# A change to a kernel

A Trainium2 kernel in raw Bass. Each change is traced through the code before it is run; then its result is given, and at the end why.

## The inputs

From the reference program:

~~~python
D_MODEL = 1024
BATCH = 1
SEQ = 512
DEPTH = 2
DEC_BATCH = 8
DEC_SEQ = 8
PAST_LEN = 2048
PAGE_SIZE = 128
N_MIXERS = 2
N_MLA_LAYERS = (DEPTH + N_MIXERS - 1) // N_MIXERS
N_SSM_LAYERS = DEPTH // N_MIXERS
N_HEADS = 16
D_NOPE = 64
D_ROPE = 32
D_V = 64
Q_LORA = 512
KV_LORA = 256
ROPE_THETA = 10000.0
Q_BLOCK = 128
D_IN_MLA = Q_LORA + KV_LORA + D_ROPE
GROUP_SIZE = 16
N_GROUPS = D_MODEL // GROUP_SIZE
STATE_DIM = 64
DT_MIN = 1e-3
DT_MAX = 1e-1
D_FF = 4 * D_MODEL
EPS = 1e-6
kernel_name = "hybrid_mla_s5_decoder_step"
~~~

The reference program's inputs, by name, type and shape:

~~~text
x_prompt: float32 [1, 512, 1024]
x_sample: float32 [8, 8, 1024]
cache_ckv: float32 [1, 160, 128, 256]
cache_kpe: float32 [1, 160, 128, 32]
state_ssm_re: float32 [1, 8, 64, 64]
state_ssm_im: float32 [1, 8, 64, 64]
page_table: int32 [8, 16]
norm_mix: float32 [2, 1024]
norm_mlp: float32 [2, 1024]
norm_final: float32 [1024]
mla_w_in: float32 [1, 1024, 800]
mla_q_norm: float32 [1, 512]
mla_kv_norm: float32 [1, 256]
mla_w_q_up: float32 [1, 512, 1536]
mla_w_kv_up: float32 [1, 256, 2048]
mla_w_o: float32 [1, 1024, 1024]
ssm_a_re: float32 [1, 64, 64]
ssm_a_im: float32 [1, 64, 64]
ssm_log_dt: float32 [1, 64]
ssm_b_re: float32 [1, 64, 64, 16]
ssm_b_im: float32 [1, 64, 64, 16]
ssm_c_re: float32 [1, 64, 16, 64]
ssm_c_im: float32 [1, 64, 16, 64]
ssm_d: float32 [1, 1024]
ssm_w_glu: float32 [1, 1024, 2048]
mlp_w1: float32 [2, 1024, 4096]
mlp_w2: float32 [2, 4096, 1024]
~~~

## The kernel

This version passes the check below. Parts that the changes do not touch are left out, as marked.

~~~python
from contextlib import ExitStack
import math
import concourse.bass as bass
from concourse import mybir
from concourse.alu_op_type import AluOpType as ALU
F32 = mybir.dt.float32
F32R = mybir.dt.float32r
BF16 = mybir.dt.bfloat16
I32 = mybir.dt.int32
ACT = mybir.ActivationFunctionType
AX = mybir.AxisListType
ds = bass.ds
P = 128
D = 1024
KT = D // P
SEQ, DEC_B, DEC_Q = 512, 8, 8
NS = DEC_B * DEC_Q
N = SEQ + NS
HALF = N // 2
HEADS, NOPE, ROPE, DV = 16, 64, 32, 64
QL_D, KV_D = 512, 256
HD = NOPE + ROPE
SCALE = HD ** -0.5
PAIRS = HEADS // 2
BLK = SEQ // P
PAGES, PAGE = 16, 128
# ... lines 27 to 33 left out
NC = N // T
PC = SEQ // T
SEG = 32
# ... lines 37 to 44 left out
HI, LO = 0, 1
# ... lines 46 to 49 left out
CREDIT = 1
class Tally:
    def __init__(self, sem):
        self.sem, self.n, self.i, self.stride, self.k = sem, 0, None, 0, 0
    def add(self, k=1):
# ... lines 55 to 62 left out
    def enter(self, i, stride):
        self.i, self.stride, self.k = i, stride, 0
    def leave(self, count):
        assert self.k == self.stride, (self.k, self.stride)
        self.n += count * self.stride
        self.i = None
def build(nc, I, O):
    ctx = ExitStack()
    with ctx:
        def sb(name, shape, dt=F32):
            return ctx.enter_context(nc.sbuf_tensor(name, shape, dt))
        def sem(name):
            return ctx.enter_context(nc.semaphore(name))
# ... lines 76 to 80 left out
        side, hR = sb_with_parts("side", [P, 2 * KT * N], [P, KT, 2, N], F32R)
# ... lines 82 to 88 left out
        ropeq = sb("ropeq", [P, N])
        ropek = sb("ropek", [P, N])
# ... lines 91 to 95 left out
        sq = sb("sq", [P, 2, N])
        kpR = sb("kpR", [P, N])
        acc = sb("acc", [P, N])
        rstd = sb("rstd", [P, N])
        tmpa = sb("tmpa", [P, 2, N])
# ... lines 101 to 105 left out
        def view(n):
            offset[0] += n
            assert offset[0] <= 18432, offset[0]
            return arena[:, offset[0] - n:offset[0]]
# ... lines 110 to 114 left out
        ckvT = view(2 * N).rearrange("p (r n) -> p r n", r=2)
        QL = view(2 * 1024).rearrange("p (r n) -> p r n", r=2)
        QPE = view(1024)
        OLT = view(2 * 1024).rearrange("p (r b n) -> p r b n", r=2, b=DEC_B)
        flat_c = view(2048)
        cq_tail = flat_z[:, offset[0] - HALF:offset[0]]
        CN = flat_c.rearrange("p (b n) -> p b n", b=DEC_B)
# ... lines 122 to 136 stand in the diff
        probT = view(2 * SEQ).rearrange("p (a t n) -> p a t n", a=2, t=BLK)
        offset[0] = mark - 1024
        SW = PAST + DEC_Q
        KP3 = cut_view(PAGES * 3 * ROPE).rearrange("p (g z n) -> p g z n", g=PAGES, z=3)
# ... lines 141 to 145 left out
        S = view(2 * SW).rearrange("p (a n) -> p a n", a=2)
# ... lines 147 to 154 left out
        KP0 = wraw[:, 1, :, :].rearrange("p k n -> p (k n)").rearrange("p (g n) -> p g n", n=ROPE)
# ... lines 156 to 181 left out
        view = in_arena
        U = flat_h.rearrange("p (g c) -> p g c", g=GROUPS)
        X = view(SEGS * GP * 2 * SEG).rearrange("p (s q a j) -> p s q a j", s=SEGS, a=2, j=SEG)
# ... lines 185 to 197 left out
        bank01 = ctx.enter_context(nc.psum_tensor("bank01", [P, 2, 512], F32))
        bank23 = ctx.enter_context(nc.psum_tensor("bank23", [P, 2, 512], F32))
        bank45 = ctx.enter_context(nc.psum_tensor("bank45", [P, 2, 512], F32))
        bank67 = ctx.enter_context(nc.psum_tensor("bank67", [P, 2, 512], F32))
# ... lines 202 to 208 stand in the diff
        HDR = nc.dram_tensor("s5_input", (D, T, NC), F32, kind="Internal").ap()
        ones_set = sem("ones_set")
        waited = sem("waited")
        const_in = sem("const_in")
# ... lines 213 to 231 left out
        var_ready = sem("var_ready")
        rstd_ready = sem("rstd_ready")
        h_ready = sem("h_ready")
# ... lines 235 to 238 left out
        pstep = sem("pstep")
# ... lines 240 to 252 stand in the diff
        kp3_hi, kp3_sb, new_hi, new_sb, qh_ready = (sem("kp3_hi"), sem("kp3_sb"), sem("new_hi"), sem("new_sb"),
# ... lines 254 to 263 left out
        y_made, yt_done, yt_sb, ca_made, kd_done, kd_sb = (sem("y_made"), sem("yt_done"), sem("yt_sb"),
                                                           sem("ca_made"), sem("kd_done"), sem("kd_sb"))
# ... lines 266 to 290 left out
        H_CKV, H_MIX1 = 0, 2
# ... lines 292 to 297 left out
        def halves(t):
            return t.rearrange("p (a n) -> p a n", a=2)
# ... lines 300 to 308 left out
        w_qup = I["mla_w_q_up"][0].rearrange("(k p) n -> p k n", p=P)
# ... lines 310 to 316 left out
        def apart(eng):
            eng.sem_inc(waited, 1)
# ... lines 319 to 324 left out
        def physical(eng, i, par, g):
            at = i * (2 * PAGES) + (par * PAGES + g)
# ... lines 327 to 334 stand in the diff
            def load_block(n, src, slot=None):
                slot = n % RAW if slot is None else slot
# ... lines 337 to 344 left out
            for half in range(2):
                cols = slice(half * (D // 2), (half + 1) * (D // 2))
# ... lines 347 to 356 left out
            sp.dma_start(ropek[64:128, :], I["c_ropek"]).then_inc(const_in, 16)
            sp.dma_start(ropeq[64:128, :], I["c_ropeq"]).then_inc(const_in, 16)
# ... lines 359 to 365 stand in the diff
            sp.wait_ge(w_lo, 3)
            c0 = QL_D + KV_D
# ... lines 368 to 381 stand in the diff
                    apart(sp)
                for a in range(2):
                    sp.dma_start(CSD[:, a, ds(c * QC, QC), :],
                                 CA[:, a, :, 1:9, :].rearrange("p q k o -> p q (k o)")).then_inc(cs_out, 16)
                sp.wait_ge(yt_sb, c + 1 + CREDIT)
                if not isinstance(c, int):
                    apart(sp)
                sp.dma_start(BSTD[:, ds(c * QC, QC), :, :], bstc[:, :, :, :]).then_inc(bs_out, 16)
                sp.wait_ge(kd_sb, c + 1 + CREDIT)
                if not isinstance(c, int):
                    apart(sp)
                for r in range(T):
                    s = T - 1 - r
                    sp.dma_start(KD[GS * r:GS * r + GS, ds(c * 8, 8), :].rearrange("i g n -> g i n"),
# ... lines 396 to 404 stand in the diff
                    dst = pages[:, 0, g, :] if isinstance(g, int) else\
# ... lines 406 to 418 stand in the diff
            def load_pages(i, par):
                at = [physical(sp, i, par, g) for g in range(PAGES)]
# ... lines 421 to 499 left out
        def _(pool):
# ... lines 501 to 507 left out
            def rest_of_weights(p):
                pool.wait_ge(wq_hi, p + 1)
                if not isinstance(p, int):
                    apart(pool)
                for h in range(2):
                    for to, at, n in ((0, 0, HD), (96, 80, 16), (112, 64, 16)):
                        pool.tensor_tensor(wqL[:, :, h, to:to + n], wq_raw[h][:, :, at:at + n],
                                           wqH[:, :, h, to:to + n].bitcast(F32), ALU.subtract).then_inc(wq_lo, 1)
# ... lines 516 to 522 left out
            for j, (x, y) in enumerate(((0, 0), (1, 1), (0, 1), (1, 0))):
                pool.tensor_tensor(tw(j), f(x), Bn[:, y, :, :], ALU.mult).then_inc(pstep, 1)
            pool.wait_ge(pstep, 4)
# ... lines 526 to 536 stand in the diff
                        .unsqueeze(3).to_broadcast(shape)
                    tv = lambda j: tp[:, j, 0:QC * n * GS].rearrange("p (z a b) -> p z a b", a=n, b=GS)
                    b = [t.unsqueeze(2).to_broadcast(shape) for t in (b_re, b_im)]
# ... lines 540 to 542 left out
                pool.wait_ge(ca_made, p * 2 + CREDIT)
# ... lines 544 to 557 left out
                apart(pool)
                pool.wait_ge(cs_out, p * 32 + CREDIT)
# ... lines 560 to 573 stand in the diff
                    apart(pool)
# ... lines 575 to 635 left out
        def _(pe):
            for s in (t_done, pv_done, sc_done, dt_done, ov_done, olt_done, uk_done, yt_done, kd_done):
                pe.sem_inc(s, CREDIT)
            def transpose(out, in_, rows=None):
                k = in_.shape[0]
                b = in_.base_partition()
                return pe.transpose(out, in_, ident[b:b + k, b:b + k])
# ... lines 643 to 724 left out
            for m in range(1, 7):
# ... lines 726 to 745 left out
                if m == 6:
                    pe.wait_ge(var_ready, 1)
                    turn_powers()
                pe.wait_ge(tile_free, T_A + max(m - 2, 0))
# ... lines 750 to 774 stand in the diff
                        ins = pe.matmul(bank45[64 * h:64 * h + 64, 0, blk * P:(blk + 1) * P],
                                        V[:, t, 64 * h:64 * h + 64], probT[:, h, t, :],
                                        start=(t == 0), stop=(t == blk))
# ... lines 778 to 785 stand in the diff
            def chunk_lags(p):
                pe.wait_ge(yt_sb, p + 1 + CREDIT)
                pe.wait_ge(ca_made, p * 2 + 2 + CREDIT)
                pe.wait_ge(bbD_sb, p * 2 + 3)
                for a in range(2):
                    for q in range(QC):
                        ins = pe.matmul(bank7[2 * GS * q:2 * GS * (q + 1), 0:P],
                                        bbD[:, a, q, :],
# ... lines 794 to 867 stand in the diff
                    pe.wait_ge(page_in[par][g // 2], b * 32 + 32 * par)
                if g == 0:
                    if first:
# ... lines 871 to 883 left out
            def group_scores(b, par, g):
                n = DEC_Q if g == 8 else 256
                bank = bank45[:, g % 2, 0:n]
# ... lines 887 to 891 left out
                cols = slice(new, new + DEC_Q) if isinstance(b, int) else ds(new, DEC_Q)
                first = True
                for wp, parts in PASSES:
                    for xp in parts:
                        for r in range(2):
                            rhs = cT[g % 3][:, xp, r, :] if g < 8 else ckvN[:, xp, r, cols]
                            pe.matmul(bank, QLb[:, par, wp, r, :], rhs, start=first, stop=False)
                            first = False
# ... lines 900 to 1143 left out
        def _(act):
            for s in (sig_ready, o_sb, p_exp, sc_sb, dt_a, yt_sb):
                act.sem_inc(s, CREDIT)
            def copy(out, in_, scale=1.0):
                return act.activation(out, in_, ACT.Copy, scale=scale)
# ... lines 1149 to 1190 left out
            def cut_block(n, raw=None, place=None):
                raw = n % RAW if raw is None else raw
                place = n % CUT if place is None else place
                q = n // RAW if isinstance(n, int) else None
                act.wait_ge(w_loaded[raw], loads(n, raw))
                if not (isinstance(n, int) and n < CUT):
# ... lines 1197 to 1203 stand in the diff
                ins.then_inc(wq_hi, 1)
            def cut_tokens(dst, ready, r0):
                for k in range(KT):
                    act.wait_ge(ready, r0 + k + 1 if r0 is not None else 1)
                    act.activation(dst[:, k, HI, :], hT[:, k, :], ACT.Copy).then_inc(h_hi, 1)
# ... lines 1209 to 1219 left out
            for m in range(6):
# ... lines 1221 to 1230 left out
                if m < 2:
                    copy(halves(ckvT[:, m, :]), src).then_inc(tile_free, 1)
                else:
                    act.activation(halves(cqH[:, m - 2, :]), src, ACT.Identity,
                                   scale=vecs[:, V_Q + m - 2:V_Q + m - 1]).then_inc(cq_hi, 1)
                if m < 2:
                    c_turned(m)
# ... lines 1238 to 1244 stand in the diff
                if m == 4:
                    cut_queries_of(0)
# ... lines 1247 to 1254 left out
            def unit_exp(p, u):
                n = (UNITS[u][1] + 1) * P
                act.wait_ge(nm_ready, p * 8 + (u + 1))
                act.activation(score_banks[u % 3][:, 0:n], score_banks[u % 3][:, 0:n], ACT.Exp,
                               bias=stat[:, u % 3:u % 3 + 1],
                               accum_out=stat[:, 3 + u % 3:4 + u % 3]).then_inc(p_exp, 1)
            def unit_turned(p, u):
                blk = UNITS[u][1]
                act.wait_ge(t_done, p * 8 + (u + 1 + CREDIT))
                act.wait_ge(pv_done, p * 8 + (u // 2 * 2 + CREDIT))
                copy(probT[:, u % 2, 0:blk + 1, :].rearrange("p t n -> p (t n)"), bank23[:, u % 2, 0:(blk + 1) * P])\
                    .then_inc(pt_sb, 1)
            def heads_out(p):
                act.wait_ge(pv_done, p * 8 + 8 + CREDIT)
                copy(hT[:, ds(p, 1), 0:SEQ].rearrange("p o n -> p (o n)"), bank45[:, 0, :]).then_inc(o_sb, 2)
# ... lines 1270 to 1302 stand in the diff
                    act.wait_ge(sc_done, ring_free(b, g))
                copy(cT[g % 3][:, HI, :, :].rearrange("p r n -> p (r n)"), bank01[:, g % 2, :]).then_inc(ct_hi, 1)
                if g % 2 == 0:
                    copy(kpT3[0:3 * ROPE, g % 3, :], bank23[0:3 * ROPE, 1, 0:256]).then_inc(kt_a, 1)
            def cut_keys(b, par):
                if isinstance(b, int) and b < 2:
                    act.wait_ge(keys0_in, 16 * 2 * PAGES)
# ... lines 1310 to 1314 left out
            def cut_queries(b, par):
                cols = slice(b * P, (b + 1) * P) if isinstance(b, int) else ds(b * P, P)
# ... lines 1317 to 1348 left out
            def probs_out(b, j):
# ... lines 1350 to 1352 left out
                if j < 4:
                    copy(PT[:, 4 * j:4 * j + 4, :].rearrange("p g n -> p (g n)"), bank6[:, :]).then_inc(dt_a, 1)
# ... lines 1355 to 1360 stand in the diff
                ins = copy(kpeN3[ROPE * z:ROPE * z + ROPE, :], kpR[64:96, SEQ:N])
# ... lines 1362 to 1520 left out
        def _(dve):
# ... lines 1522 to 1524 left out
            def own(ins):
                step.add()
                return ins.then_inc(dstep, 1)
            def settle():
                dve.wait_ge(dstep, step.now())
# ... lines 1530 to 1653 left out
            dve.tensor_scalar(v0e[:, SEQ:N], bank45[:, 1, 0:NS], EPS / D, EPS * EPS, ALU.mult, ALU.add).then_inc(rows_sb, 1)
            add_square(Q_CQ, 0)
            rest_of_latent(0)
            powers(2)
# ... lines 1658 to 1664 stand in the diff
            powers(4)
# ... lines 1666 to 1686 left out
            bank = in_banks[6 % 3]
            own(tt(halves(tmpa[64:96, 0, :]), bank[64:96, :, 0:HALF], halves(ropek[64:96, :]), ALU.mult))
            tt(halves(tmpa[64:96, 1, :]), bank[96:128, :, 0:HALF], halves(ropek[96:128, :]), ALU.mult)\
                .then_inc(tile_free, 1)
            latent_rstd(1, QL_D)
# ... lines 1692 to 1701 stand in the diff
            dve.wait_ge(pw_sb, 1)
            own(dve.tensor_copy(a8[:, 0, :], PW[:, 8, :]))
            own(dve.tensor_copy(a8[:, 1, :], PW[:, 17, :]))
            settle()
# ... lines 1706 to 1760 stand in the diff
                dve.wait_ge(kp3_hi, b + 1)
                tt(KP3[:, :, 2, :], KP[:, par, :, :], KP3[:, :, 0, :].bitcast(F32), ALU.subtract).then_inc(kp3_sb, 1)
            def rest_of_queries(b, par):
                dve.wait_ge(qh_ready, b + 1)
                cols = slice(b * P, (b + 1) * P) if isinstance(b, int) else ds(b * P, P)
# ... lines 1766 to 2088 left out
    arrays, ins, outs = {}, {}, {}
# ... lines 2090 to 2092 left out
        ins[name] = nc.dram_tensor(f"in_{name}", a.shape, mybir.dt.from_np(a.dtype), kind="ExternalInput").ap()
# ... lines 2094 to 2098 left out
~~~

## The check

Each version is built for the chip and then run in the instruction-level simulator with its race detector on. The run must end, and the outputs must be finite and agree with the reference within bounds. A version can fail by a data race, a semaphore race, a deadlock, NaN or inf, wrong values, a read of memory that it has not written, or a refusal by the build. The simulator fills memory that was never written with NaN and refuses most reads of bytes that still belong to an earlier tile.

## Change 1, to the kernel above

~~~diff
--- before.py
+++ after.py
@@ -122,15 +122,17 @@
         Cp = view(2 * GP * GS).rearrange("p (a q i) -> p a q i", a=2, q=GP)
         mark = offset[0]
         cqH = cut_view(4 * N).rearrange("p (r n) -> p r n", r=4)
-        qT = view(2 * N).rearrange("p (h n) -> p h n", h=2)
-        kT = view(2 * SEQ).rearrange("p (h n) -> p h n", h=2)
+        qT = [view(2 * N).rearrange("p (h n) -> p h n", h=2), sq[:, :, :]]
+        kT = [t.rearrange("p (h n) -> p h n", h=2)
+              for t in (view(2 * SEQ), tmpa.rearrange("p a n -> p (a n)")[:, 0:2 * SEQ])]
         V = view(BLK * P).rearrange("p (t n) -> p t n", t=BLK)
         wqH = cut_view(4 * 2 * P).rearrange("p (k h n) -> p k h n", k=4, h=2)
         wqL = wR[:, 1].rearrange("p a k n -> p (a k n)")[:, 0:1024].rearrange("p (k h n) -> p k h n", k=4, h=2)
         wq_raw = [wraw[:, s].rearrange("p k n -> p (k n)")[:, N:N + 4 * HD].rearrange("p (k n) -> p k n", k=4) for s in (0, 3)]
         cq_lo = [[wrawR[:, at + HALF * a:at + HALF * a + HALF] for a in range(2)] for at in (3 * 1024, 0, 2 * 1024, 2 * 1024 + N)]
         cq_lo[3][1] = cq_tail
-        wkv = view(2 * 2 * P).rearrange("p (r c h n) -> p r c h n", r=2, c=2, h=2)
+        wkv = [t.rearrange("p (r c h n) -> p r c h n", r=2, c=2, h=2) for t in (view(2 * 2 * P), side[:, 8704:9216])]
+        swapped_part = ropek[64:96, 0:2 * NS].rearrange("p (h n) -> p h n", h=2)
         ukT = view(4 * P).rearrange("p (a n) -> p a n", a=4)
         probs_area = view(2 * SEQ)
         probs = [probs_area[:, 0:SEQ], probs_area[:, SEQ:2 * SEQ], side[:, 8192:8192 + SEQ]]
@@ -202,7 +204,7 @@
         bank6, bank7 = bank67[:, 0, :], bank67[:, 1, :]
         pair = [bank01, bank23]
         in_banks = [bank01, bank23, bank67]
-        score_banks = [bank01[:, 0, :], bank01[:, 1, :], bank6[:, :]]
+        score_banks = [bank01[:, 0, :], bank01[:, 1, :], bank45[:, 1, :]]
         BSTD = nc.dram_tensor("s5_in_to_state", (P, GP, 2, P), F32, kind="Internal").ap()
         CSD = nc.dram_tensor("s5_state_to_out", (P, 2, GP, P), F32, kind="Internal").ap()
         KD = nc.dram_tensor("s5_in_to_out", (P, GROUPS, P), F32, kind="Internal").ap()
@@ -240,13 +242,13 @@
         dprep = sem("dprep")
         kpe_raw = sem("kpe_raw")
         nat_done, nat_sb = sem("nat_done"), sem("nat_sb")
-        hw_in, wq_hi, wq_lo, cq_hi = sem("hw_in"), sem("wq_hi"), sem("wq_lo"), sem("cq_hi")
-        q_done, qn_sb, qr_sb = sem("q_done"), sem("qn_sb"), sem("qr_sb")
+        hw_in, wq_in, wq_hi, wq_lo, cq_hi = (
+            [sem("hw_in0"), sem("hw_in1")], sem("wq_in"), sem("wq_hi"), sem("wq_lo"), sem("cq_hi"))
+        q_done, qn_sb = sem("q_done"), sem("qn_sb")
         k_done, k_sb, v_done, v_sb = sem("k_done"), sem("k_sb"), sem("v_done"), sem("v_sb")
         uk_done, uk_sb, ql_done, ql_sb = sem("uk_done"), sem("uk_sb"), sem("ql_done"), sem("ql_sb")
         s_done, nm_ready, p_exp, p_sb = sem("s_done"), sem("nm_ready"), sem("p_exp"), sem("p_sb")
         t_done, pt_sb, pv_done, o_sb = sem("t_done"), sem("pt_sb"), sem("pv_done"), sem("o_sb")
-        tab_in = sem("tab_in")
         page_in = [[sem(f"page_in{a}{c}") for c in range(4)] for a in range(2)]
         page0_in, keys0_in = sem("page0_in"), sem("keys0_in")
         keys_in = [sem(f"keys_in{a}") for a in range(2)]
@@ -327,8 +329,12 @@
             return eng.value_load(ptab[0:1, at:at + 1] if isinstance(at, int) else ptab[0:1, ds(at, 1)],
                                   min_val=0, max_val=I["cache_ckv"].shape[1] - 1)
         UNITS = [(h, blk) for blk in range(BLK) for h in range(2)]
-        def before(u, ring):
-            return max(u - ring + 1, 0)
+        def ring_of_units(p, u):
+            if u >= 3:
+                return p * 8 + (u - 2) + CREDIT
+            if isinstance(p, int) and p == 0:
+                return None
+            return p * 8 + ((7, 8, 6)[u] - 8) + CREDIT
         block = ctx.enter_context(nc.Block())
         @block.sync
         def _(sp):
@@ -359,7 +365,7 @@
             sp.dma_start(cmask[:, :], I["c_cmask"]).then_inc(const_in, 16)
             sp.dma_start(nmask[:, :], I["c_nmask"]).then_inc(const_in, 16)
             sp.dma_start(ptab[:, :], I["page_table"].rearrange("a b -> (a b)").rearrange("(o n) -> o n", o=1))\
-                .then_inc(tab_in, 16)
+                .then_inc(const_in, 16)
             for m in (4, 5):
                 load_block(m, col(w_in, 0, IN_COL[m]))
             sp.wait_ge(w_hi, 3)
@@ -368,14 +374,15 @@
             sp.dma_start(wraw[:, 2, :, 64:96], w_in[:, :, c0:c0 + 32]).then_inc(w_loaded[2], 16)
             sp.dma_start(wraw[:, 2, :, 96:112], w_in[:, :, c0 + 16:c0 + 32]).then_inc(w_loaded[2], 16)
             sp.dma_start(wraw[:, 2, :, 112:128], w_in[:, :, c0:c0 + 16]).then_inc(w_loaded[2], 16)
-            def pair_weights(p):
+            def query_weights(p):
                 for h in range(2):
-                    sp.dma_start(wq_raw[h], w_qup[:, :, ds(p * (2 * HD) + h * HD, HD)]).then_inc(hw_in, 16)
+                    sp.dma_start(wq_raw[h], w_qup[:, :, ds(p * (2 * HD) + h * HD, HD)]).then_inc(wq_in, 16)
+            def pair_weights(p, par):
                 for r in range(2):
                     for c in range(2):
-                        sp.dma_start(wkv[:, r, c, :, :],
+                        sp.dma_start(wkv[par][:, r, c, :, :],
                                      w_kvup[:, r, ds(p * (2 * P), 2 * P)].rearrange("p (h c n) -> p c h n", h=2, c=2)
-                                     [:, c]).then_inc(hw_in, 16)
+                                     [:, c]).then_inc(hw_in[par], 16)
             def chunk_out(c):
                 sp.wait_ge(ca_made, c * 2 + 2 + CREDIT)
                 if not isinstance(c, int):
@@ -396,9 +403,11 @@
                                  kdc[:, P - GS * s:2 * P - GS * s]).then_inc(kd_out, 16)
             sp.wait_ge(w_hi, 5)
             sp.wait_ge(w_lo, 5)
-            pair_weights(0)
-            sp.wait_ge(tab_in, 16)
+            query_weights(0)
+            pair_weights(0, 0)
+            sp.wait_ge(const_in, 16 * 5)
             sp.wait_ge(blk_done, B_B)
+            pair_weights(1, 1)
             def first_pages(p):
                 for j in range(2):
                     g = p * 2 + j
@@ -406,13 +415,35 @@
                         pages[:, 0, ds(g, 1), :].rearrange("p o n -> p (o n)")
                     sp.dma_start(dst, I["cache_ckv"][0][ds(physical(sp, 0, 0, g), 1)].rearrange("o p n -> (o p) n"))\
                         .then_inc(page0_in, 16)
-            with sp.Fori(0, PAIRS - 1) as p:
-                sp.wait_ge(uk_done, p + 1 + CREDIT)
+                for j in range(4):
+                    g = p * 4 + j
+                    sp.dma_start(KP0[:, ds(g, 1), :].rearrange("p o n -> p (o n)"),
+                                 I["cache_kpe"][0][ds(physical(sp, 0, 0, g), 1)].rearrange("o p n -> (o p) n"))\
+                        .then_inc(keys0_in, 16)
+            def loads_of_pair(p, par):
+                sp.wait_ge(v_done, p + 1)
                 apart(sp)
-                pair_weights(p + 1)
+                pair_weights(p + 2, par)
+                chunk_out(p - 1)
+                sp.wait_ge(wq_lo, p * 6 + 12)
+                apart(sp)
+                query_weights(p + 2)
                 first_pages(p)
-                chunk_out(p)
-            first_pages(PAIRS - 1)
+            sp.wait_ge(wq_hi, 1)
+            sp.wait_ge(wq_lo, 6)
+            query_weights(1)
+            sp.wait_ge(v_done, 1)
+            pair_weights(2, 0)
+            sp.wait_ge(wq_lo, 12)
+            query_weights(2)
+            first_pages(0)
+            loads_of_pair(1, 1)
+            with sp.Fori(0, PAIRS // 2 - 2) as i:
+                loads_of_pair(i * 2 + 2, 0)
+                loads_of_pair(i * 2 + 3, 1)
+            for p in (PAIRS - 2, PAIRS - 1):
+                chunk_out(p - 1)
+                first_pages(p)
             sp.wait_ge(q_done, 2 * PAIRS)
             for m in (0, 1, 3):
                 load_block(B_B + m, col(w_o, 0, m))
@@ -526,11 +557,11 @@
             pool.tensor_tensor(bb[:, 0], tw(0), tw(1), ALU.subtract).then_inc(bb_made, 1)
             pool.tensor_tensor(bb[:, 1], tw(2), tw(3), ALU.add).then_inc(bb_made, 1)
             pool.wait_ge(bb_made, 2)
-            pool.wait_ge(tab_in, 16)
+            pool.wait_ge(const_in, 16 * 5)
             pool.wait_ge(blk_done, B_B)
-            def chunk_of_pair(p):
-                if not isinstance(p, int):
-                    rest_of_weights(p)
+            def chunk_of_pair(p, last=False):
+                if not last:
+                    rest_of_weights(p + 1)
                 def chunk_product(n, out, b_re, b_im):
                     shape = [P, QC, n, GS]
                     pw = lambda a: PW[:, 9 * a:9 * a + n, ds(p * QC, QC)].rearrange("p k q -> p q k")\
@@ -560,14 +591,10 @@
                 apart(pool)
                 pool.tensor_tensor(CA[:, 0].rearrange("p q k o -> p (q k o)"), t[0], t[1], ALU.add).then_inc(ca_made, 1)
                 pool.tensor_tensor(CA[:, 1].rearrange("p q k o -> p (q k o)"), t[2], t[3], ALU.subtract).then_inc(ca_made, 1)
-                for j in range(4):
-                    g = p * 4 + j
-                    pool.dma_start(KP0[:, ds(g, 1), :].rearrange("p o n -> p (o n)"),
-                                   I["cache_kpe"][0][ds(physical(pool, 0, 0, g), 1)].rearrange("o p n -> (o p) n"))\
-                        .then_inc(keys0_in, 16)
             chunk_of_pair(0)
-            with pool.Fori(1, PAIRS) as p:
+            with pool.Fori(1, PAIRS - 1) as p:
                 chunk_of_pair(p)
+            chunk_of_pair(PAIRS - 1, True)
             def load_keys(i, par):
                 pool.wait_ge(kp3_sb, i * 2 + (par - 1))
                 if not isinstance(i, int):
@@ -750,25 +777,33 @@
                 block_mm(B_A + m, in_banks[m % 3], from_h, True, True)
             pe.wait_ge(pw_sb, 1)
             sum_squares(1, Q_MLP0)
-            pe.wait_ge(const_in, 16 * 4)
+            pe.wait_ge(const_in, 16 * 5)
             pe.wait_ge(tile_free, T_B)
             pe.wait_ge(mask_cut, 2)
-            def unit_scores(p, u):
+            def unit_scores(p, par, u):
                 h, blk = UNITS[u]
-                pe.wait_ge(p_sb, p * 8 + (before(u, 3) + CREDIT))
+                if u < 2:
+                    pe.wait_ge(qn_sb, p * 4 + (2 * u + 2))
+                    pe.wait_ge(k_sb, p * 2 + (u + 1))
+                if ring_of_units(p, u) is not None:
+                    pe.wait_ge(p_sb, ring_of_units(p, u))
                 n = (blk + 1) * P
                 bank = score_banks[u % 3]
-                pe.matmul(bank[:, 0:n], qT[0:HD, h, blk * P:(blk + 1) * P], kT[0:HD, h, 0:n],
-                          start=True, stop=False)
+                pe.matmul(bank[:, 0:n], qT[par][:, h, blk * P:(blk + 1) * P], kT[par][:, h, 0:n], start=True, stop=False)
                 pe.matmul(bank[:, blk * P:n], ident16[:, :], cmask16[:, :], start=False, stop=True).then_inc(s_done, 1)
             def unit_turn(p, u):
                 h, blk = UNITS[u]
+                if u >= 2 and u % 2 == 0:
+                    pe.wait_ge(pt_sb, p * 8 + (u - 1))
                 pe.wait_ge(p_sb, p * 8 + (u + 1 + CREDIT))
                 for t in range(blk + 1):
                     ins = transpose(bank23[:, u % 2, t * P:(t + 1) * P], probs[u % 3][:, t * P:(t + 1) * P])
                 ins.then_inc(t_done, 1)
             def pair_values(p, u):
                 blk = UNITS[u][1]
+                if u == 0:
+                    pe.wait_ge(v_sb, p + 1)
+                    pe.wait_ge(o_sb, p * 2 + CREDIT)
                 pe.wait_ge(pt_sb, p * 8 + (u + 2))
                 for t in range(blk + 1):
                     for h in range(2):
@@ -778,8 +813,7 @@
                 ins.then_inc(pv_done, 2)
             def chunk_turn(p):
                 pe.wait_ge(y_made, p * 2 + 2 + CREDIT)
-                pe.wait_ge(ql_sb, p * 4 + 4 + CREDIT)
-                for a, bank in enumerate((bank45[:, 1, :], bank7)):
+                for a, bank in enumerate((bank6, bank7)):
                     for q in range(QC):
                         ins = transpose(bank[:, q * P:(q + 1) * P], Y[:, a, q, :])
                 ins.then_inc(yt_done, 1)
@@ -794,74 +828,111 @@
                                         CA[:, a, q, 0:8, :].rearrange("p k o -> p (k o)"),
                                         start=(a == 0), stop=(a == 1))
                 ins.then_inc(kd_done, 1)
-            def keys_product(p):
-                pe.wait_ge(hw_in, p * 96 + 96)
+            def keys_product(p, par):
+                pe.wait_ge(hw_in[par], (p - par) * 32 + 64)
                 for r in range(2):
-                    ins = pe.matmul(bank6[:, :], wkv[:, r, 0, :, :].rearrange("p h n -> p (h n)"), ckvT[:, r, 0:SEQ],
+                    ins = pe.matmul(bank6[:, :], wkv[par][:, r, 0, :, :].rearrange("p h n -> p (h n)"), ckvT[:, r, 0:SEQ],
                                     start=(r == 0), stop=(r == 1))
                 ins.then_inc(k_done, 1)
-            def pair_of_heads(p, last):
-                pe.wait_ge(hw_in, p * 96 + 96)
+            def query_product(p, h, banks):
                 pe.wait_ge(wq_lo, p * 6 + 6)
-                for h in range(2):
-                    for a in range(2):
-                        cols = slice(a * HALF, (a + 1) * HALF)
-                        for j, (w, x) in enumerate(((wqH, HI), (wqH, LO), (wqL, HI))):
-                            for k in range(4):
-                                ins = pe.matmul(pair[h][:, a, 0:HALF], w[:, k, h, :], cqH[:, k, cols] if x == HI else cq_lo[k][a],
-                                                start=(j == k == 0), stop=(j == 2 and k == 3))
-                    ins.then_inc(q_done, 1)
-                pe.wait_ge(h_ready, H_CKV + 2)
-                pe.wait_ge(var_ready, 2)
-                if isinstance(p, int) and p == 0:
-                    keys_product(p)
-                pe.wait_ge(qn_sb, p * 2 + 1)
-                pe.wait_ge(qr_sb, p * 2 + 1)
-                pe.wait_ge(k_sb, p * 2 + 1)
-                pe.wait_ge(kpe_raw, 1)
-                unit_scores(p, 0)
-                pe.wait_ge(o_sb, p * 2 + CREDIT)
-                pe.wait_ge(yt_sb, p + CREDIT)
+                for a in range(2):
+                    cols = slice(a * HALF, (a + 1) * HALF)
+                    for j, (w, x) in enumerate(((wqH, HI), (wqH, LO), (wqL, HI))):
+                        for k in range(4):
+                            ins = pe.matmul(banks[:, a, 0:HALF], w[:, k, h, :], cqH[:, k, cols] if x == HI else cq_lo[k][a],
+                                            start=(j == k == 0), stop=(j == 2 and k == 3))
+                ins.then_inc(q_done, 1)
+            def values_product(par):
                 for t in range(BLK):
                     for r in range(2):
-                        ins = pe.matmul(bank45[:, 1, t * P:(t + 1) * P], ckvT[:, r, t * P:(t + 1) * P],
-                                        wkv[:, r, 1, :, :].rearrange("p h n -> p (h n)"), start=(r == 0), stop=(r == 1))
+                        ins = pe.matmul(bank7[:, t * P:(t + 1) * P], ckvT[:, r, t * P:(t + 1) * P],
+                                        wkv[par][:, r, 1, :, :].rearrange("p h n -> p (h n)"), start=(r == 0), stop=(r == 1))
                 ins.then_inc(v_done, 1)
+            def turn_up_keys(par, bank):
                 for h in range(2):
                     for r in range(2):
-                        ins = transpose(bank45[0:NOPE, 0, (2 * h + r) * P:(2 * h + r + 1) * P], wkv[:, r, 0, h, :])
+                        ins = transpose(bank[0:NOPE, (2 * h + r) * P:(2 * h + r + 1) * P], wkv[par][:, r, 0, h, :])
                 ins.then_inc(uk_done, 1)
-                pe.wait_ge(qn_sb, p * 2 + 2)
-                pe.wait_ge(qr_sb, p * 2 + 2)
-                pe.wait_ge(k_sb, p * 2 + 2)
-                unit_scores(p, 1)
+            def latent_queries(p, par):
                 pe.wait_ge(uk_sb, p + 1)
-                pe.wait_ge(ql_sb, p * 4 + CREDIT)
-                pe.wait_ge(kd_sb, p + CREDIT)
+                pe.wait_ge(qn_sb, p * 4 + 4)
                 for h in range(2):
                     for r in range(2):
-                        ins = pe.matmul(bank7[:, (2 * h + r) * NS:(2 * h + r + 1) * NS], ukT[0:NOPE, 2 * h + r, :],
-                                        qT[0:NOPE, h, SEQ:N], start=True, stop=True)
+                        ins = pe.matmul(bank6[:, (2 * h + r) * NS:(2 * h + r + 1) * NS], ukT[0:NOPE, 2 * h + r, :],
+                                        qT[par][0:NOPE, h, SEQ:N], start=True, stop=True)
                 ins.then_inc(ql_done, 1)
-                for u in range(8):
-                    if u + 2 < 8:
-                        unit_scores(p, u + 2)
-                    if u == 4:
-                        chunk_turn(p)
-                    if u == 6 and not last:
-                        keys_product(p + 1)
-                    if u == 7:
-                        chunk_lags(p)
-                    unit_turn(p, u)
-                    if u == 2:
-                        pe.wait_ge(v_sb, p + 1)
-                    if u >= 2 and u % 2 == 0:
-                        pair_values(p, u - 2)
+            def pair_of_heads(p, par, first=False, last=False):
+                unit_turn(p, 0)
+                unit_turn(p, 1)
+                unit_scores(p, par, 4)
+                if not first:
+                    pe.wait_ge(v_sb, p + 1)
+                    chunk_lags(p - 1)
+                if not last:
+                    pe.wait_ge(ql_sb, p * 4 + 4 + CREDIT)
+                    keys_product(p + 1, 1 - par)
+                unit_scores(p, par, 5)
+                unit_turn(p, 2)
+                pair_values(p, 0)
+                unit_scores(p, par, 6)
+                unit_turn(p, 3)
+                if not last:
+                    pe.wait_ge(k_sb, p * 2 + 4)
+                    if first:
+                        pe.wait_ge(v_sb, 1)
+                    else:
+                        pe.wait_ge(kd_sb, p + CREDIT)
+                    query_product(p + 1, 0, bank67)
+                unit_scores(p, par, 7)
+                unit_turn(p, 4)
+                pair_values(p, 2)
+                unit_turn(p, 5)
+                if not last:
+                    pe.wait_ge(qn_sb, p * 4 + 6)
+                    query_product(p + 1, 1, bank67)
+                unit_turn(p, 6)
+                pair_values(p, 4)
+                if not last:
+                    if first:
+                        pe.wait_ge(kpe_raw, 2)
+                    unit_scores(p + 1, 1 - par, 0)
+                unit_turn(p, 7)
+                if not last:
+                    unit_scores(p + 1, 1 - par, 1)
+                    pe.wait_ge(qn_sb, p * 4 + 8)
+                else:
+                    pe.wait_ge(ql_sb, 4 * PAIRS + CREDIT)
+                    pe.wait_ge(kd_sb, PAIRS - 1 + CREDIT)
+                chunk_turn(p)
+                if not last:
+                    unit_scores(p + 1, 1 - par, 2)
                 pair_values(p, 6)
-            pair_of_heads(0, False)
-            with pe.Fori(1, PAIRS - 1) as p:
-                pair_of_heads(p, False)
-            pair_of_heads(PAIRS - 1, True)
+                if not last:
+                    pe.wait_ge(yt_sb, p + 1 + CREDIT)
+                    unit_scores(p + 1, 1 - par, 3)
+                    turn_up_keys(1 - par, bank6)
+                    values_product(1 - par)
+                    latent_queries(p + 1, 1 - par)
+            for h in range(2):
+                query_product(0, h, pair[h])
+            pe.wait_ge(h_ready, H_CKV + 2)
+            pe.wait_ge(var_ready, 2)
+            keys_product(0, 0)
+            turn_up_keys(0, bank45[:, 0, :])
+            values_product(0)
+            pe.wait_ge(kpe_raw, 1)
+            for u in range(3):
+                unit_scores(0, 0, u)
+            pe.wait_ge(k_sb, 2)
+            latent_queries(0, 0)
+            unit_scores(0, 0, 3)
+            pair_of_heads(0, 0, first=True)
+            with pe.Fori(0, PAIRS // 2 - 1) as i:
+                pair_of_heads(i * 2 + 1, 1)
+                pair_of_heads(i * 2 + 2, 0)
+            pair_of_heads(PAIRS - 1, 1, last=True)
+            chunk_lags(PAIRS - 1)
             def turn_pages(b, par, g):
                 first = isinstance(b, int) and b == 0
                 if g % 2 == 0 and not first:
@@ -1197,7 +1268,9 @@
                     act.wait_ge(blk_done, n - CUT + 1)
                 act.activation(wR[:, place, HI, :, :], wraw[:, raw, :, :], ACT.Copy).then_inc(w_hi, 1)
             def cut_queries_of(p):
-                act.wait_ge(hw_in, p * 96 + 96)
+                act.wait_ge(wq_in, p * 32 + 32)
+                if not (isinstance(p, int) and p == 0):
+                    act.wait_ge(q_done, p * 2)
                 for h in range(2):
                     for to, at, n in ((0, 0, HD), (96, 80, 16), (112, 64, 16)):
                         ins = act.activation(wqH[:, :, h, to:to + n], wq_raw[h][:, :, at:at + n], ACT.Copy)
@@ -1238,7 +1311,7 @@
                 if m == 2:
                     act.wait_ge(r0_stat, 2)
                     act.activation(stat[:, BLK + 1:2 * BLK + 2], stat[:, BLK + 1:2 * BLK + 2], ACT.Sqrt).then_inc(r0_root, 1)
-                    act.wait_ge(const_in, 16 * 4)
+                    act.wait_ge(const_in, 16 * 5)
                     act.wait_ge(head_in, 16 * 7)
                     copy(ident16[:, :], ident[:, :]).then_inc(mask_cut, 1)
                     copy(cmask16[:, :], cmask[:, :]).then_inc(mask_cut, 1)
@@ -1270,33 +1343,57 @@
             def chunk_turned(p):
                 act.wait_ge(yt_done, p + 1 + CREDIT)
                 act.wait_ge(bs_out, p * 16 + CREDIT)
-                for a, bank in enumerate((bank45[:, 1, :], bank7)):
+                for a, bank in enumerate((bank6, bank7)):
                     ins = copy(bstc[:, :, a, :], bank.rearrange("p (q n) -> p q n", q=QC))
                 ins.then_inc(yt_sb, 1)
+            def chunk_inputs(p):
                 act.wait_ge(kd_done, p + CREDIT)
                 for half in range(2):
                     rows = slice(64 * half, 64 * half + 64)
                     copy(bbD[rows, :, :, GS * half:GS * half + GS], bb[rows, :, ds(p * QC, QC), :]).then_inc(bbD_sb, 1)
-            def pair_of_heads(p, last):
+            def keys_out(p, par):
                 act.wait_ge(k_done, p + 1)
-                copy(kT[0:NOPE, 0, :], bank6[0:NOPE, :]).then_inc(k_sb, 1)
-                copy(kT[0:NOPE, 1, :], bank6[NOPE:P, :]).then_inc(k_sb, 1)
+                for h in range(2):
+                    copy(kT[par][0:NOPE, h, :], bank6[64 * h:64 * h + 64, :]).then_inc(k_sb, 1)
+            def up_keys_out(p, bank):
                 act.wait_ge(uk_done, p + 1 + CREDIT)
-                copy(ukT[0:NOPE, :, :].rearrange("p a n -> p (a n)"), bank45[0:NOPE, 0, :]).then_inc(uk_sb, 1)
-                unit_exp(p, 0)
-                unit_exp(p, 1)
-                for u in range(8):
-                    unit_turned(p, u)
-                    if u + 2 < 8:
-                        unit_exp(p, u + 2)
-                    if u == 1 and not last:
-                        cut_queries_of(p + 1)
-                    if u == 5:
-                        chunk_turned(p)
+                copy(ukT[0:NOPE, :, :].rearrange("p a n -> p (a n)"), bank[0:NOPE, :]).then_inc(uk_sb, 1)
+            def pair_of_heads(p, par, last=False):
+                if not last:
+                    cut_queries_of(p + 1)
+                unit_exp(p, 3)
+                unit_turned(p, 0)
+                unit_turned(p, 1)
+                if not last:
+                    keys_out(p + 1, 1 - par)
+                unit_exp(p, 4)
+                unit_exp(p, 5)
+                unit_turned(p, 2)
+                unit_turned(p, 3)
+                unit_exp(p, 6)
+                unit_turned(p, 4)
+                unit_exp(p, 7)
+                unit_turned(p, 5)
+                chunk_inputs(p)
+                unit_turned(p, 6)
+                unit_turned(p, 7)
+                if not last:
+                    unit_exp(p + 1, 0)
+                chunk_turned(p)
+                if not last:
+                    unit_exp(p + 1, 1)
+                    unit_exp(p + 1, 2)
+                    up_keys_out(p + 1, bank6)
                 heads_out(p)
-            with act.Fori(0, PAIRS - 1) as p:
-                pair_of_heads(p, False)
-            pair_of_heads(PAIRS - 1, True)
+            keys_out(0, 0)
+            up_keys_out(0, bank45[:, 0, :])
+            for u in range(3):
+                unit_exp(0, u)
+            pair_of_heads(0, 0)
+            with act.Fori(0, PAIRS // 2 - 1) as i:
+                pair_of_heads(i * 2 + 1, 1)
+                pair_of_heads(i * 2 + 2, 0)
+            pair_of_heads(PAIRS - 1, 1, last=True)
             def pages_turned(b, par, g):
                 act.wait_ge(ct_done, b * 8 + (g + 1))
                 if not (isinstance(b, int) and b == 0 and g < 3):
@@ -1355,6 +1452,7 @@
                 else:
                     copy(PTN[0:DEC_Q, :], bank6[0:DEC_Q, 0:P]).then_inc(dt_a, 1)
             act.wait_ge(ql_sb, 4 * PAIRS + CREDIT)
+            act.wait_ge(ca_made, 2 * PAIRS + CREDIT)
             cut_keys(0, 0)
             copy(ckvN[:, HI, :, :], ckvT[:, :, SEQ:N])
             for z in range(3):
@@ -1658,7 +1756,7 @@
             cut_rest(5)
             add_square(Q_CQ + 1, 1)
             rest_of_latent(1)
-            dve.wait_ge(const_in, 16 * 4)
+            dve.wait_ge(const_in, 16 * 5)
             dve.wait_ge(rows_done, 2)
             tt(ropek[64:128, 0:SEQ], ropek[64:128, 0:SEQ], bank45[64:128, 0, :], ALU.mult)
             tt(ropek[64:128, SEQ:N], ropek[64:128, SEQ:N], bank45[64:128, 1, 0:NS], ALU.mult).then_inc(rows_sb, 1)
@@ -1692,10 +1790,14 @@
             dve.wait_ge(tile_free, T_B)
             own(tt(kpR[64:96, :], tmpa[64:96, 0, :], tmpa[64:96, 1, :], ALU.add))
             settle()
-            for h in range(2):
-                ins = dve.tensor_copy(kT[64:96, h, :], kpR[64:96, 0:SEQ])
-            ins.then_inc(kpe_raw, 1)
+            def rotary_keys(par):
+                for at in (64, 96):
+                    ins = dve.tensor_copy(kT[par][at:at + ROPE, :, :],
+                                          kpR[64:96, 0:SEQ].unsqueeze(1).to_broadcast([ROPE, 2, SEQ]))
+                ins.then_inc(kpe_raw, 1)
+            rotary_keys(0)
             dve.wait_ge(rstd_ready, 2)
+            own(dve.tensor_scalar(ropeq[0:NOPE, :], rstd[0:NOPE, :], SCALE, None, ALU.mult))
             own(tt(ropeq[64:128, :], ropeq[64:128, :], rstd[64:128, :], ALU.mult))
             own(dve.tensor_reduce(same[:, :], ident.rearrange("p (j o) -> p o j", o=GS), AX.X, ALU.add))
             own(dve.memset(kdc[:, 0:P], 0.0))
@@ -1706,55 +1808,86 @@
             def unit_max(p, u):
                 n = (UNITS[u][1] + 1) * P
                 dve.wait_ge(s_done, p * 8 + (u + 1))
-                dve.wait_ge(p_exp, p * 8 + (before(u, 3) + CREDIT))
+                if ring_of_units(p, u) is not None:
+                    dve.wait_ge(p_exp, ring_of_units(p, u))
                 dve.tensor_reduce(stat[:, u % 3:u % 3 + 1], score_banks[u % 3][:, 0:n], AX.X, ALU.max, negate=True)\
                     .then_inc(nm_ready, 1)
             def unit_scale(p, u):
                 n = (UNITS[u][1] + 1) * P
                 dve.wait_ge(p_exp, p * 8 + (u + 1 + CREDIT))
-                dve.wait_ge(t_done, p * 8 + (before(u, 3) + CREDIT))
+                if ring_of_units(p, u) is not None:
+                    dve.wait_ge(t_done, ring_of_units(p, u))
                 c = u % 3
                 own(dve.reciprocal(stat[:, 32 + c:33 + c], stat[:, 3 + c:4 + c]))
                 settle()
                 dve.tensor_scalar(probs[c][:, 0:n], score_banks[c][:, 0:n], stat[:, 32 + c:33 + c], None, ALU.mult)\
                     .then_inc(p_sb, 1)
-            with dve.Fori(0, PAIRS) as p:
-                step.enter(p, 4 + 8)
+            def queries_out(p, par, h, banks):
+                dve.wait_ge(q_done, p * 2 + (h + 1))
+                tt(halves(qT[par][:, h, :]), banks[:, :, 0:HALF], halves(ropeq[:, :]), ALU.mult).then_inc(qn_sb, 1)
+                tt(swapped_part[:, h, :], banks[96:128, 1, HALF - NS:HALF], ropeq[96:128, SEQ:N], ALU.mult).then_inc(qn_sb, 1)
+            def rotary_rows(p, par):
+                dve.wait_ge(qn_sb, p * 4 + 4)
                 for h in range(2):
-                    dve.wait_ge(q_done, p * 2 + (h + 1))
-                    dve.scalar_tensor_tensor(out=halves(qT[0:NOPE, h, :]), in0=pair[h][0:NOPE, :, 0:HALF], scalar=SCALE,
-                                             in1=halves(rstd[0:NOPE, :]), op0=ALU.mult, op1=ALU.mult).then_inc(qn_sb, 1)
-                    own(tt(halves(tmpa[64:96, 0, :]), pair[h][64:96, :, 0:HALF], halves(ropeq[64:96, :]), ALU.mult))
-                    own(tt(halves(tmpa[64:96, 1, :]), pair[h][96:128, :, 0:HALF], halves(ropeq[96:128, :]), ALU.mult))
-                    settle()
-                    tt(qT[64:96, h, :], tmpa[64:96, 0, :], tmpa[64:96, 1, :], ALU.add).then_inc(qr_sb, 1)
-                    dve.wait_ge(qr_sb, p * 2 + (h + 1))
-                unit_max(p, 0)
+                    tt(QPE[0:ROPE, :].rearrange("p (t h) -> p t h", h=HEADS)[:, :, ds(p * 2 + h, 1)],
+                       qT[par][64:96, h, SEQ:N].unsqueeze(2), swapped_part[:, h, :].unsqueeze(2), ALU.add).then_inc(ql_sb, 1)
+            def latent_queries(p):
+                dve.wait_ge(ql_done, p + 1)
                 for h in range(2):
-                    dve.tensor_copy(QPE[0:ROPE, :].rearrange("p (t h) -> p t h", h=HEADS)[:, :, ds(p * 2 + h, 1)],
-                                    qT[64:96, h, SEQ:N].unsqueeze(2)).then_inc(ql_sb, 1)
-                unit_max(p, 1)
-                def latent_queries():
-                    dve.wait_ge(ql_done, p + 1)
-                    for h in range(2):
-                        dve.tensor_copy(QL[:, :, :].rearrange("p r (t h) -> p r t h", h=HEADS)[:, :, :, ds(p * 2 + h, 1)],
-                                        bank7[:, 2 * h * NS:(2 * h + 2) * NS].rearrange("p (r t o) -> p r t o", r=2, o=1))\
-                            .then_inc(ql_sb, 1)
-                for u in range(8):
-                    unit_scale(p, u)
-                    if u + 2 < 8:
-                        unit_max(p, u + 2)
-                    if u == 0:
-                        latent_queries()
-                    if u == 1:
-                        dve.wait_ge(v_done, p + 1)
-                        dve.tensor_copy(V[:, :, :].rearrange("p t n -> p (t n)"), bank45[:, 1, :]).then_inc(v_sb, 1)
+                    dve.tensor_copy(QL[:, :, :].rearrange("p r (t h) -> p r t h", h=HEADS)[:, :, :, ds(p * 2 + h, 1)],
+                                    bank6[:, 2 * h * NS:(2 * h + 2) * NS].rearrange("p (r t o) -> p r t o", r=2, o=1))\
+                        .then_inc(ql_sb, 1)
+            def values_out(p):
+                dve.wait_ge(v_done, p + 1)
+                dve.wait_ge(pv_done, p * 8 + CREDIT)
+                dve.tensor_copy(V[:, :, :].rearrange("p t n -> p (t n)"), bank7[:, :]).then_inc(v_sb, 1)
+            def lags_out(p):
                 dve.wait_ge(kd_done, p + 1 + CREDIT)
                 dve.wait_ge(kd_out, p * (16 * T) + CREDIT)
                 dve.scalar_tensor_tensor(out=kdc[:, P:P + GS], in0=same[:, :], scalar=vecs[:, ds(p + V_D, 1)],
                                          in1=bank7[:, 0:GS], op0=ALU.mult, op1=ALU.add)
                 dve.tensor_copy(kdc[:, P + GS:2 * P], bank7[:, GS:P]).then_inc(kd_sb, 1)
-                step.leave(PAIRS)
+            def pair_of_heads(p, par, first=False, last=False):
+                unit_max(p, 2)
+                unit_max(p, 3)
+                unit_scale(p, 1)
+                unit_scale(p, 2)
+                values_out(p)
+                latent_queries(p)
+                unit_scale(p, 3)
+                unit_max(p, 4)
+                if not first:
+                    lags_out(p - 1)
+                unit_max(p, 5)
+                unit_scale(p, 4)
+                unit_max(p, 6)
+                unit_scale(p, 5)
+                if not last:
+                    queries_out(p + 1, 1 - par, 0, bank67)
+                unit_max(p, 7)
+                unit_scale(p, 6)
+                unit_scale(p, 7)
+                if not last:
+                    queries_out(p + 1, 1 - par, 1, bank67)
+                    unit_max(p + 1, 0)
+                    unit_scale(p + 1, 0)
+                    unit_max(p + 1, 1)
+                    rotary_rows(p + 1, 1 - par)
+            for h in range(2):
+                queries_out(0, 0, h, pair[h])
+            unit_max(0, 0)
+            rotary_keys(1)
+            unit_scale(0, 0)
+            unit_max(0, 1)
+            rotary_rows(0, 0)
+            pair_of_heads(0, 0, first=True)
+            with dve.Fori(0, PAIRS // 2 - 1) as i:
+                step.enter(i, 2 * 8)
+                pair_of_heads(i * 2 + 1, 1)
+                pair_of_heads(i * 2 + 2, 0)
+                step.leave(PAIRS // 2 - 1)
+            pair_of_heads(PAIRS - 1, 1, last=True)
+            lags_out(PAIRS - 1)
             dve.wait_ge(s_done, 8 * PAIRS)
             dve.wait_ge(t_done, 8 * PAIRS + CREDIT)
             def rest_of_keys(b, par):
~~~

### Trace

1. Hunks, in order.
- Buffers: `qT`, `kT`, `wkv` become two-entry lists. The second entries are `sq`, `tmpa` columns 0:1024, and `side[:, 8704:9216]`. `swapped_part` lies on `ropek[64:96, 0:128]`.
- `score_banks[2]` moves from `bank6` to `bank45[:, 1, :]`.
- Semaphores: `hw_in` is split by parity, `wq_in` is new, `qr_sb` and `tab_in` are gone. `const_in` now counts 5 DMAs.
- `ring_of_units` replaces `before`.
- SP: loads run two pairs ahead, and the `KP0` loads move here from Pool.
- Pool: `rest_of_weights(p + 1)` is called one pair early.
- PE, ACT, DVE: pairs are software-pipelined, units 0 to 3 of the next pair are issued inside this one, and `chunk_lags` runs one pair late.
- ACT gains a wait on `ca_made` before `cut_keys(0, 0)`.

2. Space and extents. The arena `view` calls keep their order and sizes. `side` holds 2*8*576 = 9216 columns. `probs[2]` ends at 8704, and `wkv[1]` ends at 9216 exactly. `tmpa` has 1152 columns and `sq` is 2 by 576, so both fit.

3. Arithmetic of the 128-row score. Rows 0:64 of `qT` are bank times `ropeq[0:64]`, which is now `rstd * SCALE`. Rows 64:96 and 96:128 are the two rotary products. `rotary_keys` copies `kpR[64:96]` to key rows 64 and 96, so the contraction sums both products, as the old addition did. For the decode tokens, `HALF - NS` = 224 in half 1 is column 512, so `swapped_part` holds the right 64 columns. Both SBUF inputs of `rotary_rows` start at partition 64, so the quadrant hazard that the Trainium skill describes for VectorE does not arise. `queries_out` has one PSUM input and one SBUF input, which is legal.

4. Is `kT[1]` or `qT[1]` written over live scratch? `rotary_keys(1)` follows the settled sum that read `tmpa`. PE's sums of squares, which wait for `sq_used`, precede `query_product(1, ...)`, hence `q_done`, in PE order. PE reads rows 96:128 of `kT[1]` first in pair 1, behind `pe.wait_ge(kpe_raw, 2)`.

5. Weights. Each parity gets 4 DMAs, or 64, per pair. `(p - par) * 32 + 64` gives p=0: 64, p=2: 128, p=1: 64, p=7: 256. Reloading waits for `v_done` p+1. `values_product(p)` is the last reader of `wkv[par]`, so that closes the overwrite. SP issues pair weights 0, 1, 2, then 3 to 7 from `loads_of_pair(1..5)`, eight in all. Query weights: 0, 1, 2, then 3 to 7. `wq_raw` is overwritten only after `wq_lo` covers the previous pair, and Pool had waited for `wq_hi`. `wqH` and `wqL` are overwritten after `act.wait_ge(q_done, p * 2)`.

6. Other SP counts. `chunk_out` runs for 0 to 4, then 5 and 6, the same set as the old loop's 0 to 6. The final one must be in unprinted lines, as before. `first_pages` runs 8 times: 16 latent pages and 32 key pages, matching `16 * 2 * PAGES`. `const_in` at 80 counts the four constants plus `ptab`. Every printed wait uses 5.

7. Ring of three. In a pair, slot 0 holds units 0, 3, 6, slot 1 holds 1, 4, 7, slot 2 holds 2, 5. The previous users of units 0, 1, 2 are 6, 7, 5 of the last pair, so counts 7, 8, 6 minus 8 are right. For u=3 the wait is p*8+1, which is unit 0. At p=0 the first three have no predecessor. Do counters stay monotone over the interleaving? DVE maxima run 0,1 then 2 to 7; scales 0, then 1 to 7; ACT exps 3 to 7, then 0 to 2. Each is in order.

8. Banks 6 and 7 in a middle pair p. PE writes, with closing waits: `chunk_lags(p-1)` on 7 after `v_sb` p+1; `keys_product` on 6 after `ql_sb` 4p+4; `query_product` head 0 on both after `k_sb` 2p+4 and `kd_sb` p; head 1 after `qn_sb` 4p+6; `chunk_turn` on both after 4p+8; `turn_up_keys` and `values_product` after `yt_sb` p+1; `latent_queries` on 6 after `uk_sb`. Every reuse has a reader's wait. In the last pair `ql_sb` and `kd_sb` stand in.

9. Banks 2, 3, 4. `unit_turn` at even u waits for `pt_sb` of u-2. Turn 3 has no wait of its own, but `pair_values(p, 0)` before it waited for p*8+2; turns 5 and 7 close likewise. Unit 0 of the next pair follows `pair_values(p, 6)`. Bank 4 is protected by `o_sb`. In the first pair its transposed keys are read before `uk_sb`, which PE awaited. The early `turn_up_keys(0, bank45[:, 0, :])` follows `tile_free` T_B, whose last DVE increment comes after the DVE reads of `bank45` in the rope rows. What `latent_rstd` reads is left out; `var_ready` 2 is awaited first.

10. Is `swapped_part` overwritten while still read? The next `queries_out` needs `q_done`. PE issued that product after waiting for `ql_sb` 4p+4, which includes `rotary_rows(p)`. `V` is guarded by `pv_done` p*8, `ukT` by PE order before `uk_done`.

11. Deadlock search at the pair boundary. PE's next unit 3 waits for `yt_sb` p+1 and scale 0. ACT's `chunk_turned` comes after exp 0, which needs max 0 and score 0; score 0 is issued before `chunk_turn`, and max 0 needs nothing from it. DVE stops at max 3 of the next pair, having done max 2, so exp 2 proceeds, then `up_keys_out`, then `uk_sb`, then `ql_done`. No cycle there. PE's unit 4 needs scale 1, which DVE does before `values_out`. Scale 3 needs exp 3, behind `cut_queries_of(p+1)`, whose `wq_in` comes from `loads_of_pair(p-1)`. That needed `kd_sb` p-1, set in pair p-1. In `loads_of_pair(1)`, `wq_lo` 18 needs Pool's chunk 1, which starts with those weights once query weights 2 arrive. Those were issued before. Pool's `cs_out` for chunk p comes from `chunk_out(p-1)`, gated by `v_done` p+1, set at the end of PE's pair p-1. It moves.

12. DVE tally. Each pair body has seven scales plus the next unit 0, so two give 16, matching `step.enter(i, 2 * 8)`. The loop of 3 covers pairs 1 to 6.

13. `KP0` from SP. It lies in raw slot 1. `cq_lo` uses slots 0, 2, 3, and block reads ended by `blk_done` B_B. ACT's key cut overlaid work that Pool's DMA order once implied finished; the new `ca_made` wait at 2*8 restores that.

14. Weighing. No printed line leaves an access unordered, and no cycle appears. The riskiest new access is `query_product` head 0 over `bank67`, closed by `pe.wait_ge(k_sb, p * 2 + 4)` with `pe.wait_ge(kd_sb, p + CREDIT)`. Remaining doubt lies in unprinted users of `side` columns 8704 on, and of `tmpa` and `sq`. The forecast is a pass.

Verdict before the run: it passes the check (chance of passing: 77 in 100).

### Result

The version passed the check. It also gave the right result on a Trainium2 chip.

## Why change 1 passed

A near version failed with a data race:

~~~text
PsumBankConflict: PSUM bank conflict (core 0): PE WRITE(bank23) and the earlier Activation READ(bank23) both use PSUM bank 2, partitions 0-31, and nothing orders them: the earlier instruction is Activation instruction #88 and engine PE is only synchronized with Activation instructions through #80.
Prior Instruction I-10426 : ACT Activation wait:S[pv_done]>=1 out=[dt.float32@arena_set+17408:[[18432, 128], [1, 128]]] in=[dt.float32@bank23_set:[[1024, 128], [1, 128]], 0, 1, 0] func=ActivationFunctionType.Copy  update:S[pt_sb]++1
[cut]
~~~

From that version to this one:

~~~diff
--- before.py
+++ after.py
@@ -794,4 +794,6 @@
             def unit_turn(p, u):
                 h, blk = UNITS[u]
+                if u >= 2 and u % 2 == 0:
+                    pe.wait_ge(pt_sb, p * 8 + (u - 1))
                 pe.wait_ge(p_sb, p * 8 + (u + 1 + CREDIT))
                 for t in range(blk + 1):
~~~

The easiest place to break was bank 2, `bank23[:, 0, ...]`, shared by the even turns. In the old order ACT ran `unit_turned(p, u)` before `unit_exp(p, u + 2)`, so PE's `p_sb` wait for unit 2 also implied that unit 0 had been copied out. The change puts exponents 2 and 3 before `unit_turned(p, 0)`, and exponents 4 and 5 before `unit_turned(p, 2)`. `p_sb` therefore no longer implies the copy.

The added line `pe.wait_ge(pt_sb, p * 8 + (u - 1))` asks for 1, 3 and 5 in pair 0 at u = 2, 4, 6, which are the copies of units 0, 2 and 4. The odd turns follow `pair_values`, which waited for 2, 4 and 6.

The near version lacks that line. Its message names an ACT copy of 128 columns with `wait:S[pv_done]>=1`, which fits unit 0 of pair 0. The PE write, not printed as an instruction, is likely `unit_turn(0, 2)`. The message gives the rule that accesses by two engines to one bank and partitions must be ordered. The PSUM page agrees: such an overlap raises `PSUM_COLLISION`, with wrong data likely. The near version on the chip: not run.

The trace in hindsight. The forecast was right. Step 9 decided it: it names the even-turn `pt_sb` wait and covers turns 3, 5 and 7 through `pair_values`. It does not say that the ACT reorder made the wait necessary, and step 14 ranked `bank67` as the riskiest place instead.

Recounted: weight counts 64, 128, 64, 256; 16 scales per loop trip; 32 key pages; ring counts 7, 8, 6.

Step 6's last `chunk_out`, step 9's remark on `tile_free` T_B and step 13's account of the key cut rested on left-out lines. The pass settles in the simulator the doubt over other users of `side`, `tmpa` and `sq`. The chip run shows right values only.

To carry over. When a software-pipelining change moves one engine's producing step ahead of its copy out of a PSUM bank, recheck each wait that covered that copy only through program order, and require the copy's own count, or another wait that still implies the copy, before the bank is rewritten.
